# Last MLP block split into token halves, with the final norm and output stores overlapped

A Trainium2 kernel in raw Bass, reviewed for correctness before it was run.

## The reference

~~~python
import math
import jax, jax.numpy as jnp
from jax import lax
import numpy as np
D_MODEL = 1024
BATCH = 1
SEQ = 512
DEPTH = 1
CHUNK = 64
EPS = 1e-6
N_BRANCH = 3
SSD_D_INNER = D_MODEL
SSD_HEAD_DIM = 64
SSD_N_HEADS = SSD_D_INNER // SSD_HEAD_DIM
SSD_N_GROUPS = 2
SSD_HEADS_PER_GROUP = SSD_N_HEADS // SSD_N_GROUPS
SSD_D_STATE = 128
SSD_CONV = 4
SSD_CONV_DIM = SSD_D_INNER + 2 * SSD_N_GROUPS * SSD_D_STATE
ATT_HEAD_DIM = 64
ATT_N_HEADS = 8
ATT_N_KV = 2
ATT_REP = ATT_N_HEADS // ATT_N_KV
ATT_WINDOW = 128
ATT_WIN_CHUNKS = (ATT_WINDOW + CHUNK - 1) // CHUNK
ATT_BAND = (ATT_WIN_CHUNKS + 1) * CHUNK
N_BUCKETS = 32
MAX_DISTANCE = 128
POOL_WIDTH = D_MODEL // 2
POOL_WINDOWS = (2, 4, 8, 16)
POOL_GROUP = POOL_WIDTH // len(POOL_WINDOWS)
D_FF = 4 * D_MODEL
GATE_END = N_BRANCH * D_MODEL
Z_END = GATE_END + SSD_D_INNER
XBC_END = Z_END + SSD_CONV_DIM
DT_END = XBC_END + SSD_N_HEADS
Q_END = DT_END + ATT_N_HEADS * ATT_HEAD_DIM
K_END = Q_END + ATT_N_KV * ATT_HEAD_DIM
V_END = K_END + ATT_N_KV * ATT_HEAD_DIM
IN_COLS = V_END + POOL_WIDTH
kernel_name = "hybrid_ssd_swa_pool_trunk"
def rmsnorm(x, w):
    xf = x.astype(jnp.float32)
    y = xf * lax.rsqrt(jnp.mean(xf * xf, axis=-1, keepdims=True) + EPS)
    return (y * w.astype(jnp.float32)).astype(x.dtype)
def t5_buckets(rel):
    nb = N_BUCKETS // 2
    out = (rel > 0).astype(jnp.int32) * nb
    n = jnp.abs(rel)
    max_exact = nb // 2
    nf = jnp.maximum(n, 1).astype(jnp.float32)
    large = max_exact + (jnp.log(nf / max_exact) / math.log(MAX_DISTANCE / max_exact)
                         * (nb - max_exact)).astype(jnp.int32)
    large = jnp.minimum(large, nb - 1)
    return out + jnp.where(n < max_exact, n, large)
def ssd_mixer(z, xbc, dt_raw, conv_w, conv_b, dt_bias, a_log, d_skip, norm_w):
    b, s, _ = xbc.shape
    nc = s // CHUNK
    G, R, P, N = SSD_N_GROUPS, SSD_HEADS_PER_GROUP, SSD_HEAD_DIM, SSD_D_STATE
    xbc = lax.conv_general_dilated(
        xbc, conv_w[:, None, :].astype(xbc.dtype), window_strides=(1,),
        padding=[(SSD_CONV - 1, 0)], dimension_numbers=('NWC', 'WIO', 'NWC'),
        feature_group_count=SSD_CONV_DIM) + conv_b.astype(xbc.dtype)
    xbc = jax.nn.silu(xbc).astype(jnp.float32)
    xs, bm, cm = jnp.split(xbc, [SSD_D_INNER, SSD_D_INNER + G * N], axis=-1)
    xs = xs.reshape(b, nc, CHUNK, G, R, P)
    bm = bm.reshape(b, nc, CHUNK, G, N)
    cm = cm.reshape(b, nc, CHUNK, G, N)
    dt = jax.nn.softplus(dt_raw.astype(jnp.float32) + dt_bias.astype(jnp.float32))
    dt = dt.reshape(b, nc, CHUNK, G, R)
    a = -jnp.exp(a_log.astype(jnp.float32)).reshape(G, R)
    a_cs = jnp.cumsum(dt * a, axis=2)
    a_t = jnp.moveaxis(a_cs, 2, -1)
    xdt = xs * dt[..., None]
    seg = a_t[..., :, None] - a_t[..., None, :]
    causal = jnp.tril(jnp.ones((CHUNK, CHUNK), dtype=bool))
    lmat = jnp.exp(jnp.where(causal, seg, -jnp.inf))
    cb = jnp.einsum('bclgn,bcsgn->bcgls', cm, bm)
    y_diag = jnp.einsum('bcgls,bcgrls,bcsgrp->bclgrp', cb, lmat, xdt)
    decay_states = jnp.exp(a_t[..., -1:] - a_t)
    chunk_states = jnp.einsum('bclgn,bcgrl,bclgrp->bcgrpn', bm, decay_states, xdt)
    chunk_decay = jnp.exp(a_t[..., -1])
    def step(h, inp):
        st, dec = inp
        return h * dec[..., None, None] + st, h
    h0 = jnp.zeros((b, G, R, P, N), jnp.float32)
    _, prev = lax.scan(step, h0, (jnp.moveaxis(chunk_states, 1, 0),
                                  jnp.moveaxis(chunk_decay, 1, 0)))
    prev = jnp.moveaxis(prev, 0, 1)
    y_off = jnp.einsum('bclgn,bcgrpn,bcgrl->bclgrp', cm, prev, jnp.exp(a_t))
    y = y_diag + y_off + xs * d_skip.astype(jnp.float32).reshape(G, R)[..., None]
    y = y.reshape(b, s, SSD_D_INNER) * jax.nn.silu(z.astype(jnp.float32))
    yg = y.reshape(b, s, G, SSD_D_INNER // G)
    yg = yg * lax.rsqrt(jnp.mean(yg * yg, axis=-1, keepdims=True) + EPS)
    y = yg.reshape(b, s, SSD_D_INNER) * norm_w.astype(jnp.float32)
    return y.astype(z.dtype)
def swa_sink_attention(q, k, v, sinks, rel_bias):
    b, s, _ = q.shape
    nc = s // CHUNK
    G, R, Dh = ATT_N_KV, ATT_REP, ATT_HEAD_DIM
    pad = ATT_WIN_CHUNKS * CHUNK
    q = q.reshape(b, nc, CHUNK, G, R, Dh)
    def band(t):
        t = jnp.pad(t, ((0, 0), (pad, 0), (0, 0))).reshape(b, nc + ATT_WIN_CHUNKS, CHUNK, G, Dh)
        return jnp.concatenate([t[:, i:i + nc] for i in range(ATT_WIN_CHUNKS + 1)], axis=2)
    kb, vb = band(k), band(v)
    scores = jnp.einsum('bcqgrd,bckgd->bcgrqk', q, kb).astype(jnp.float32) * (Dh ** -0.5)
    qpos = jnp.arange(CHUNK, dtype=jnp.int32)
    kpos = jnp.arange(ATT_BAND, dtype=jnp.int32) - pad
    bucket = t5_buckets(kpos[None, :] - qpos[:, None])
    bias = jnp.moveaxis(rel_bias.astype(jnp.float32)[bucket], -1, 0).reshape(G, R, CHUNK, ATT_BAND)
    key_abs = jnp.arange(nc, dtype=jnp.int32)[:, None] * CHUNK + kpos[None, :]
    valid = (key_abs >= 0)[None, :, None, None, None, :]
    scores = jnp.where(valid, scores + bias, -jnp.inf)
    sink = jnp.broadcast_to(sinks.astype(jnp.float32).reshape(1, 1, G, R, 1, 1),
                            scores.shape[:-1] + (1,))
    probs = jax.nn.softmax(jnp.concatenate([scores, sink], axis=-1), axis=-1)[..., :-1]
    out = jnp.einsum('bcgrqk,bckgd->bcqgrd', probs.astype(vb.dtype), vb)
    return out.reshape(b, s, ATT_N_HEADS * Dh)
def pool_mixer(u, pool_w, pool_scale):
    b, s, _ = u.shape
    uf = u.astype(jnp.float32)
    cs = jnp.pad(jnp.cumsum(uf, axis=1), ((0, 0), (1, 0), (0, 0)))
    t = jnp.arange(s, dtype=jnp.int32)
    groups = []
    for gi, w in enumerate(POOL_WINDOWS):
        c = cs[:, :, gi * POOL_GROUP:(gi + 1) * POOL_GROUP]
        lagged = jnp.pad(c, ((0, 0), (w - 1, 0), (0, 0)))[:, :s]
        cnt = jnp.minimum(t + 1, w).astype(jnp.float32)
        groups.append((c[:, 1:] - lagged) / cnt[None, :, None]
                      - uf[:, :, gi * POOL_GROUP:(gi + 1) * POOL_GROUP])
    pooled = jnp.stack(groups, axis=2)
    mixed = jnp.einsum('bsgc,gcd->bsgd', pooled, pool_w.astype(jnp.float32))
    mixed = mixed.reshape(b, s, POOL_WIDTH) * pool_scale.astype(jnp.float32)
    return mixed.astype(u.dtype)
def setup_inputs(seed: int = 0) -> dict:
    key = jax.random.key(seed)
    ks = jax.random.split(key, 24)
    f32 = jnp.float32
    nrm = lambda k, shape, scale: jax.random.normal(k, shape, f32) * scale
    dt0 = jnp.exp(jax.random.uniform(ks[5], (DEPTH, SSD_N_HEADS), f32,
                                     math.log(1e-3), math.log(1e-1)))
    return {
        "x": nrm(ks[0], (BATCH, SEQ, D_MODEL), 1.0),
        "norm1_w": 1.0 + nrm(ks[1], (DEPTH, D_MODEL), 0.05),
        "w_in": nrm(ks[2], (DEPTH, D_MODEL, IN_COLS), D_MODEL ** -0.5),
        "ssd_conv_w": nrm(ks[3], (DEPTH, SSD_CONV, SSD_CONV_DIM), SSD_CONV ** -0.5),
        "ssd_conv_b": nrm(ks[4], (DEPTH, SSD_CONV_DIM), 0.01),
        "ssd_dt_bias": dt0 + jnp.log(-jnp.expm1(-dt0)),
        "ssd_a_log": jnp.log(jax.random.uniform(ks[6], (DEPTH, SSD_N_HEADS), f32, 1.0, 16.0)),
        "ssd_d": 1.0 + nrm(ks[7], (DEPTH, SSD_N_HEADS), 0.1),
        "ssd_norm_w": 1.0 + nrm(ks[8], (DEPTH, SSD_D_INNER), 0.05),
        "attn_sinks": nrm(ks[9], (DEPTH, ATT_N_HEADS), 0.5),
        "rel_bias": nrm(ks[10], (N_BUCKETS, ATT_N_HEADS), 0.5),
        "pool_w": nrm(ks[11], (DEPTH, len(POOL_WINDOWS), POOL_GROUP, POOL_GROUP), POOL_GROUP ** -0.5),
        "pool_scale": 1.0 + nrm(ks[12], (DEPTH, POOL_WIDTH), 0.1),
        "w_up_ssd": nrm(ks[13], (DEPTH, SSD_D_INNER, D_MODEL), SSD_D_INNER ** -0.5),
        "w_up_attn": nrm(ks[14], (DEPTH, ATT_N_HEADS * ATT_HEAD_DIM, D_MODEL), (ATT_N_HEADS * ATT_HEAD_DIM) ** -0.5),
        "w_up_pool": nrm(ks[15], (DEPTH, POOL_WIDTH, D_MODEL), POOL_WIDTH ** -0.5),
        "w_out": nrm(ks[16], (DEPTH, D_MODEL, D_MODEL), D_MODEL ** -0.5),
        "norm2_w": 1.0 + nrm(ks[17], (DEPTH, D_MODEL), 0.05),
        "w_mlp_in": nrm(ks[18], (DEPTH, D_MODEL, D_FF), D_MODEL ** -0.5),
        "w_mlp_out": nrm(ks[19], (DEPTH, D_FF, D_MODEL), D_FF ** -0.5),
        "final_norm_w": 1.0 + nrm(ks[20], (D_MODEL,), 0.05),
    }
def reference(x, norm1_w, w_in, ssd_conv_w, ssd_conv_b, ssd_dt_bias, ssd_a_log, ssd_d,
              ssd_norm_w, attn_sinks, rel_bias, pool_w, pool_scale, w_up_ssd, w_up_attn,
              w_up_pool, w_out, norm2_w, w_mlp_in, w_mlp_out, final_norm_w):
    for layer in range(DEPTH):
        h = rmsnorm(x, norm1_w[layer])
        proj = h @ w_in[layer]
        gates, z, xbc, dt_raw, q, k, v, u = jnp.split(
            proj, [GATE_END, Z_END, XBC_END, DT_END, Q_END, K_END, V_END], axis=-1)
        y_ssd = ssd_mixer(z, xbc, dt_raw, ssd_conv_w[layer], ssd_conv_b[layer],
                          ssd_dt_bias[layer], ssd_a_log[layer], ssd_d[layer], ssd_norm_w[layer])
        y_att = swa_sink_attention(q, k, v, attn_sinks[layer], rel_bias)
        y_pool = pool_mixer(u, pool_w[layer], pool_scale[layer])
        g_ssd, g_att, g_pool = jnp.split(jax.nn.sigmoid(gates), N_BRANCH, axis=-1)
        merged = (g_ssd * (y_ssd @ w_up_ssd[layer])
                  + g_att * (y_att @ w_up_attn[layer])
                  + g_pool * (y_pool @ w_up_pool[layer]))
        x = x + merged @ w_out[layer]
        h = rmsnorm(x, norm2_w[layer])
        x = x + jnp.square(jax.nn.relu(h @ w_mlp_in[layer])) @ w_mlp_out[layer]
    return rmsnorm(x, final_norm_w)
_drawn_inputs = setup_inputs
def setup_inputs(seed=0):
    import zlib
    import numpy as np
    out = dict(_drawn_inputs(seed))
    spreads = {}
    factors = {'ssd_conv_b': 8.0, 'attn_sinks': 8.0}
    for name, (base, spread) in spreads.items():
        noise = np.random.default_rng([zlib.crc32(name.encode()), seed]).standard_normal(out[name].shape)
        drawn = base * np.exp(spread * noise) if base else spread * noise
        out[name] = __import__('jax').numpy.asarray(drawn.astype(out[name].dtype))
    for name, factor in factors.items():
        out[name] = (out[name] * factor).astype(out[name].dtype)
    return out
~~~

## The kernel before

This version passed the check below.

Parts that the change does not touch are left out, as marked.

~~~python
import math
from contextlib import ExitStack
import numpy as np
import concourse.bass as bass
from concourse import mybir
F32 = mybir.dt.float32
F32R = mybir.dt.float32r
ALU = mybir.AluOpType
ACT = mybir.ActivationFunctionType
AX = mybir.AxisListType
P = 128
D, T, DFF = 1024, 512, 4096
KT = D // P
TT = T // P
EPS = 1e-6
HEADS, GROUPS, HD = 16, 2, 64
GH = HEADS // GROUPS
GW = GH * HD
XS_TILES, CONV_TILES = 8, 12
B_TILE, C_TILE = 8, 10
TAPS = 4
AH, AG, AI = 8, 2, 4
BAND = 2 * P
MASKED = -1e30
POOLS = 4
PAD = 16
SERIES = 8
SLOTS = 4
AHEAD = 2
U_K, U_V, U_CONV = 0, 1, 2
U_Q = U_CONV + CONV_TILES
U_U = U_Q + AI
U_Z = U_U + POOLS
U_GATE = U_Z + 8
N_GATE = 3 * KT
U_UP = U_GATE + N_GATE
U_OUT = U_UP + 2 * KT
U_MLP = U_OUT + KT
N_QUARTER = DFF // D
UNITS = U_MLP + 2 * KT * N_QUARTER
STEPS = 8
PER_STEP = N_GATE // STEPS
TURN_BANKS = [0, 1, 6, 7]
TURN_AT = [2, 4]
WARM_UP = 16
SQUARES_AFTER = [[], [0], [], [1], [2], [3], [4], [5, 6, 7]]
MLP_BLOCKS = [(0, 0), (0, 1), (1, 0), (0, 2), (1, 1), (0, 3), (1, 2), (1, 3)]
V_N1, V_N2, V_NF, V_NS, V_CB, V_PS, V_CW = 0, 8, 16, 24, 32, 44, 48
V_ALL = V_CW + CONV_TILES * TAPS
R_DTB, R_ALOG, R_DSKIP, R_SINK = 0, 16, 32, 48
R_ALL = R_SINK + AH
RELS = 384
def reads_before(u):
    return u if u < U_Z else u - 8 if u < U_UP else u - 8 - 2 * KT
Z_BANKS = [[4, 5, 6, 7], [0, 1, 2, 3]]
def plus(i, n):
    return n if i is None else i * SLOTS + n
def peeled(engine, b, body):
    first, last = b == 0, b == len(MLP_BLOCKS) - 1
    if first:
        for j in range(SLOTS):
            body(b, j, None)
    if last:
        for j in range(KT):
            body(b, j, None)
    else:
        with engine.Fori(1 if first else 0, KT // SLOTS) as i:
            for j in range(SLOTS):
                body(b, j, i)
def first_key_tile(s):
    return 1 if s < GROUPS else 0
def spread(t, column, pattern, partitions=P):
    a = t[0:partitions]
    return bass.AP(a.tensor, a.offset + column, [a.ap[0], *pattern])
class Order:
    def __init__(self, engine, sem):
        self.engine, self.sem, self.n = engine, sem, 0
    def after(self, instruction):
        instruction.then_inc(self.sem, 1)
        self.n += 1
        return self.n
    def wait(self, mark):
        self.engine.wait_ge(self.sem, mark)
    def link(self, instruction):
        self.wait(self.after(instruction))
def build(nc, xt, wstream, wdt, vecs, rows, relb, poolw, eye, tri, onehot, cnt, out):
    acs_dram = nc.dram_tensor("acs_scratch", (TT * HEADS, P), F32, kind="Internal").ap()
    rel_dram = nc.dram_tensor("rel_scratch", (AH, P, RELS), F32, kind="Internal").ap()
    with ExitStack() as ctx:
# ... lines 90 to 175 left out
        ps = ctx.enter_context(nc.psum_tensor("ps", [P, 8, T], F32))
        def sem(name):
            return ctx.enter_context(nc.semaphore(name))
# ... lines 179 to 212 left out
        def _(sp):
            def load_w(u):
                sp.dma_start(w_raw[:, u, :], wstream[u]).then_inc(w_loaded[u], 16)
            sp.dma_start(wdt_raw[:], wdt).then_inc(wdt_loaded, 16)
            for k in range(KT):
                sp.dma_start(x_raw[:, k, :], xt[:, k, :]).then_inc(x_loaded[k], 16)
                if k == 0 or k == 3:
                    load_w(k // 3)
            load_w(2)
            sp.dma_start(eye_sb[:], eye).then_inc(eye_loaded, 16)
            load_w(3)
            sp.dma_start(row[:], bass.AP(rows.tensor, rows.offset, [[0, P], [1, R_ALL]])).then_inc(consts_loaded, 16)
            sp.dma_start(tri_sb[:], tri).then_inc(consts_loaded, 16)
            sp.dma_start(relb_sb[0:32, :], relb).then_inc(rel_loaded, 16)
            sp.dma_start(onehot_sb[0:32, :], onehot).then_inc(rel_loaded, 16)
            sp.dma_start(cnt_sb[:], cnt).then_inc(consts_loaded, 16)
            sp.dma_start(poolw_sb[:], poolw).then_inc(consts_loaded, 16)
            main = (UNITS - SLOTS) // SLOTS
            with sp.Fori(0, main) as i:
                for j in range(SLOTS):
                    sp.wait_ge(unit_done, i * SLOTS + (j + 1))
                    sp.dma_start(w_raw[:, j, :], wstream[i * SLOTS + (SLOTS + j)]).then_inc(w_loaded[j], 16)
            for u in range(SLOTS * (main + 1), UNITS):
                sp.wait_ge(unit_done, u - SLOTS + 1)
                sp.dma_start(w_raw[:, u % SLOTS, :], wstream[u]).then_inc(w_loaded[u % SLOTS], 16)
            for n in range(KT):
                sp.wait_ge(out_ready, n + 1)
                sp.dma_start(out[:, n, :], y_out[:, n, :]).then_inc(out_stored, 16)
            sp.wait_ge(out_stored, 16 * KT)
        @block.tensor
        def _(pe):
            def passes(bank, whi, wlo, hi, lo, start, stop):
                pe.matmul(bank, whi, hi, start=start, stop=False)
                pe.matmul(bank, whi, lo, start=False, stop=False)
                return pe.matmul(bank, wlo, hi, start=False, stop=stop)
            def tile_passes(u, k, bank, hi, lo):
                w = slice(k * P, (k + 1) * P)
                return passes(ps[:, bank, :], w_hi[:, u % SLOTS, w], w_lo[:, u % SLOTS, w], hi[:, k, :], lo[:, k, :],
                              k == 0, k == KT - 1)
            def unit(u, i, bank, hi, lo, before=None):
                pe.wait_ge(w_ready, plus(i, u + 1))
                for k in range(KT):
                    if before:
                        before(k)
                    mm = tile_passes(u, k, bank, hi, lo)
                mm.then_inc(unit_done, 1)
            def projection(u, hi, lo, i=None, before=None):
                n = reads_before(u)
                if n >= 2:
                    pe.wait_ge(acc_read, plus(i, n - 1))
                unit(u, i, n % 2, hi, lo, before)
            def column_sums(n, squares):
                pe.wait_ge(sq_read, (KT - 1) * n)
                for c in range(TT):
                    tok = slice(c * P, (c + 1) * P)
                    pe.matmul(ps[:, 2, tok], msum[:, tok], ones[:], start=(c == 0), stop=False)
                pe.wait_ge(sq_ready, KT * n)
                for c in range(TT):
                    tok = slice(c * P, (c + 1) * P)
                    mm = pe.matmul(ps[:, 2, tok], squares[:, tok], ones[:], start=False, stop=(c == TT - 1))
                mm.then_inc(ms_ready, 1)
            def spread_rinv(n):
                pe.wait_ge(diag_ready, n)
                pe.matmul(ps[:, 2, :], ones[:], diag.rearrange("p c q -> p (c q)"), start=True, stop=True)\
                    .then_inc(rinv_ps, 1)
            pe.wait_ge(set_ready, 1)
            for _ in range(WARM_UP):
                pe.matmul(ps[:, 7, 0:P], ones[:], ones[:], start=True, stop=True)
            for tiles_k in (range(0, KT // 2), range(KT // 2, KT)):
                pe.wait_ge(wdt_ready, 1)
                for k in tiles_k:
                    pe.wait_ge(xl_ready, k + 1)
                    pe.matmul(ps[0:2 * HEADS, 4, :], wdt_hl[:, k, :], xh[:, k, :], start=(k == 0), stop=False)
                    mm = pe.matmul(ps[0:2 * HEADS, 4, :], wdt_hl[:, k, :], xl[:, k, :], start=False, stop=(k == KT - 1))
                if k == KT - 1:
                    mm.then_inc(dt_ps, 1)
                for u in (U_K, U_V):
                    pe.wait_ge(w_ready, u + 1)
                    for k in tiles_k:
                        if u == U_V and k == KT - 2:
                            spread_rinv(1)
                        mm = tile_passes(u, k, u, xh, xl)
                    if k == KT - 1:
                        mm.then_inc(unit_done, 1)
                        if u == U_K:
                            column_sums(1, sq[:, 1, :])
            pe.wait_ge(eye_loaded, 16)
            pe.wait_ge(dt_read, 1)
            for c in range(TT):
                mm = pe.transpose(ps[:, 5, c * 2 * HEADS:(c + 1) * 2 * HEADS], dt_fm[0:2 * HEADS, c * P:(c + 1) * P],
                                  eye_sb[0:2 * HEADS, 0:2 * HEADS])
            mm.then_inc(dt_t_ready, 1)
            with pe.Fori(0, CONV_TILES // SLOTS) as i:
                for j in range(SLOTS):
                    projection(U_CONV + j, xh, xl, i)
            pe.wait_ge(rel_loaded, 32)
            pe.matmul(ps[0:AH, 3, 0:RELS], relb_sb[0:32, :], onehot_sb[0:32, :], start=True, stop=True)\
                .then_inc(rel_ps, 1)
            for j in range(AI):
                projection(U_Q + j, xh, xl)
                if j == 0:
                    for c in range(TT):
                        mm = pe.transpose(ps[:, 6, c * P:(c + 1) * P], v_fm[:, c * P:(c + 1) * P], eye_sb[:])
                    mm.then_inc(v_tp, 1)
                    pe.wait_ge(dta_ready, 1)
                    pe.matmul(ps[:, 7, 0:TT * HEADS], tri_sb[:], dta.rearrange("p c h -> p (c h)"),
                              start=True, stop=True).then_inc(acs_ps, 1)
                if j == 2:
                    pe.wait_ge(acs_ready, 1)
# ... lines 322 to 325 left out
            def att_a(s):
# ... lines 327 to 329 left out
                for i in range(AI):
                    col = (i % 2) * BAND
                    mm = pe.matmul(ps[:, 4 + i // 2, col + first:col + BAND], q_sb[half, i, j * P:(j + 1) * P],
                                   k_sb[half, (j - 1) * P + first:(j + 1) * P], start=True, stop=True)
                mm.then_inc(att_s, 1)
            def att_b(s):
                pe.wait_ge(att_p, s + 1)
# ... lines 337 to 340 left out
                for kt in range(first_key_tile(s), 2):
                    for i in range(AI):
                        mm = pe.transpose(ps[:, 6 + kt, i * P:(i + 1) * P], probs[:, i, kt * P:(kt + 1) * P], eye_sb[:])
                mm.then_inc(att_pt, 1)
            def att_c(s):
                j, g = divmod(s, 2)
                half = slice(g * HD, (g + 1) * HD)
                pe.wait_ge(att_pt_ready, s + 1)
                for kt in range(first_key_tile(s), 2):
                    mm = pe.matmul(ps[half, 6, :], v_sb[:, j - 1 + kt, half], probs_t[:, kt].rearrange("p i q -> p (i q)"),
                                   start=(kt == first_key_tile(s)), stop=(kt == 1))
                mm.then_inc(att_o, 1)
            for half in range(2):
                before = [(dt_read, 1), (acs_t_ready, 1), (v_ready, 1), (acs_ready, 1)] if half == 0 else [
                    (acc_read, reads_before(U_Z - 1)), (acc_read, reads_before(U_Z - 1) + 1),
                    (rinv_ready, 1), (rel_ready, 1)]
                for j in range(4):
# ... lines 358 to 361 left out
                    if half == 1 and j == 3:
                        att_b(0)
                    pe.wait_ge(w_ready, u + 1)
                    for c in range(TT):
                        if j == 0:
# ... lines 367 to 373 left out
                        if j == 3 and c < TT - 1:
                            mm.then_inc(z_ps, 1)
                    mm.then_inc(unit_done, 1)
            def ssd_a(s):
                c, g = divmod(s, 2)
# ... lines 379 to 387 left out
                pe.matmul(ps[:, 3, 0:P], conv[:, B_TILE + g, tok], conv[:, C_TILE + g, tok],
                          start=True, stop=True).then_inc(ssd_in, 1)
            def ssd_b(s):
                c, g = divmod(s, 2)
# ... lines 392 to 397 left out
                for h in range(GH):
                    mm = pe.matmul(ps[:, 4, h * HD:(h + 1) * HD], abc[:, s % 2, h, :], xdt[:, h * HD:(h + 1) * HD],
                                   start=True, stop=True)
                mm.then_inc(ssd_out, 1)
            for s in range(STEPS):
                u = U_GATE + PER_STEP * s
# ... lines 404 to 417 left out
            def turn(tiles_f):
                for f in tiles_f:
                    if f >= len(TURN_BANKS):
                        pe.wait_ge(yl_ready, f - len(TURN_BANKS) + 1)
                    for c in range(TT):
                        mm = pe.transpose(ps[:, TURN_BANKS[f % 4], c * P:(c + 1) * P], y_sb[:, c, f * P:(f + 1) * P],
                                          eye_sb[:])
                    mm.then_inc(yt_ps, 1)
            pe.wait_ge(ssd_read, STEPS)
            for n in range(KT):
                u = U_UP + n
                pe.wait_ge(w_ready, u + 1)
                if n >= 2:
                    pe.wait_ge(up_read, n - 1)
                for part, (hi, lo) in enumerate([(ah, al), (ph, pl[:, :, PAD:])]):
                    if n == 0:
                        pe.wait_ge(branch_ready, 4 * (part + 1))
                    for k in range(4):
                        w = slice((4 * part + k) * P, (4 * part + k + 1) * P)
                        mm = passes(ps[:, 2 + 2 * part + n % 2, :], w_hi[:, u % SLOTS, w], w_lo[:, u % SLOTS, w],
                                    hi[:, k, :], lo[:, k, :], k == 0, k == 3)
                mm.then_inc(unit_done, 1)
                if n == TURN_AT[0]:
                    pe.wait_ge(acc_read, reads_before(U_UP - 1) + 1)
                    pe.wait_ge(ysc_ready, STEPS)
                    turn(range(4))
# ... lines 444 to 446 left out
            with pe.Fori(0, KT // SLOTS) as i:
                for j in range(SLOTS):
                    pe.wait_ge(up_read, plus(i, KT + j - 1))
                    unit(U_UP + KT + j, i, 6 + j % 2, xh, xl)
            with pe.Fori(0, KT // SLOTS) as i:
                for j in range(SLOTS):
                    projection(U_OUT + j, mh, ml, i, (lambda k: pe.wait_ge(ml_ready, k + 1)) if j == 0 else None)
            for b, (second, quarter) in enumerate(MLP_BLOCKS):
                base = U_MLP + KT * b
                if second:
                    pe.wait_ge(hl_ready, KT * (quarter + 1))
                    hi, lo = hh[:, quarter % 2], hl[:, quarter % 2]
                else:
                    hi, lo = xh, xl
                if b == 0:
                    projection(base, hi, lo, before=lambda k: pe.wait_ge(xl_ready, KT + k + 1))
                    column_sums(2, sq2[:, 1, :])
                    projection(base + 1, hi, lo, before=lambda k: spread_rinv(2) if k == KT // 2 else None)
                    for j in range(2, SLOTS):
                        projection(base + j, hi, lo)
                with pe.Fori(1 if b == 0 else 0, KT // SLOTS) as i:
                    for j in range(SLOTS):
                        projection(base + j, hi, lo, i)
            column_sums(3, sq2[:, 1, :])
            spread_rinv(3)
        @block.scalar
        def _(act):
            def wait(signal, value):
                act.wait_ge(signal, value)
                act.wait_ge(set_ready, 1)
            def split(u, i=None):
                slot, rounds = u % SLOTS, u // SLOTS + 1
                if u >= UNITS:
                    return
                act.wait_ge(w_loaded[slot], 16 * rounds if i is None else i * 16 + 16 * rounds)
                nc.scalar.copy(w_hi[:, slot, :], w_raw[:, slot, :]).then_inc(w_hi_ready, 1)
            def rms(n):
                act.wait_ge(ms_ready, n)
                nc.scalar.activation(std[:], ps[:, 2, :].rearrange("p (c q) -> p c q", c=TT)[:, :, 0], ACT.Sqrt, bias=eps[:],
                                     scale=1.0 / D).then_inc(rms_ready, 1)
            def copy_rinv(n):
                act.wait_ge(rinv_ps, n)
                nc.scalar.copy(rinv[:], ps[:, 2, :]).then_inc(rinv_ready, 1)
            def load_abc(s):
                act.dma_start(abc[:, s % 2], bass.AP(acs_dram.tensor, acs_dram.offset + s * GH * P, [[0, P], [1, GH * P]]))\
                    .then_inc(abc_loaded[s % 2], 16)
            def chunk_decay(s):
                act.wait_ge(abc_loaded[s % 2], 16 * (s // 2 + 1))
                nc.scalar.activation(dec[:, s % 2, :], abc[:, s % 2, :, P - 1], ACT.Exp).then_inc(dec_ready, 1)
            act.dma_start(vec[:], vecs).then_inc(vec_loaded, 16)
            act.wait_ge(set_ready, 1)
            nc.scalar.activation(std[:, 0:1], eps[:], ACT.Sqrt)
            act.wait_ge(wdt_loaded, 16)
            nc.scalar.copy(wdt_hl[:, :, 0:HEADS], wdt_raw[:]).then_inc(wdt_hi_ready, 1)
            act.wait_ge(vec_loaded, 16)
            for k in range(KT):
# ... lines 503 to 507 left out
                for f in SQUARES_AFTER[k]:
                    if f >= 2:
                        act.wait_ge(sq_read, f - 1)
                    nc.scalar.activation(sq[:, f % 2, :], x_raw[:, f, :], ACT.Square).then_inc(sq_ready, 1)
            act.wait_ge(dt_ps, 1)
            nc.scalar.copy(dt_fm[0:2 * HEADS, :], ps[0:2 * HEADS, 4, :]).then_inc(dt_read, 1)
# ... lines 514 to 522 left out
            def silu(n, j, i=None):
                wait(cacc_done, plus(i, n + 1))
                nc.scalar.activation(conv[:, plus(i, n), :], cacc[:, j % 2, :], ACT.Silu).then_inc(conv_ready, 1)
            def conv_unit(j, i=None):
                split(U_CONV + AHEAD + j, i)
                if i is not None or j > 0:
                    silu(j - 1, j - 1, i)
                wait(acc_read, plus(i, reads_before(U_CONV + j) + 1))
                nc.scalar.activation(cacc[:, j % 2, :], pre[:, j % 2, 3:3 + T], ACT.Identity,
                                     bias=vec[:, bass.ts(plus(i, 0) + (V_CB + j), 1)],
# ... lines 533 to 540 left out
            for j in range(AI):
                split(U_Q + AHEAD + j)
                if j == 0:
                    act.wait_ge(rel_ps, 1)
                    nc.scalar.copy(relv_sb[0:AH, :], ps[0:AH, 3, 0:RELS]).then_inc(rel_ready, 1)
                    act.wait_ge(rel_ready, 1)
                    act.dma_start(rel_dram, spread(relv_sb, 0, [[0, P], [1, RELS]], AH)).then_inc(rel_stored, 16)
                if j == 1:
                    act.wait_ge(v_tp, 1)
# ... lines 550 to 578 left out
            for half in range(2):
                for j in range(4):
# ... lines 581 to 586 left out
                    if j == 3:
                        for c in range(TT):
                            if c < TT - 1:
                                act.wait_ge(z_ps, (TT - 1) * half + c + 1)
                            else:
                                act.wait_ge(unit_done, U_Z + 4 * half + 4)
                            nc.scalar.activation(y_sb[:, c, half * T:(half + 1) * T], ps[:, Z_BANKS[half][c], :],
                                                 ACT.Silu, scale=rtok[:, c:c + 1]).then_inc(z_read, 1)
            def gate(n):
                act.wait_ge(acc_read, reads_before(U_GATE + n) + 1)
                nc.scalar.activation(gates[:, n, :], gates[:, n, :], ACT.Tanh, scale=0.5).then_inc(gate_ready, 1)
            def att_output(s):
                j, g = divmod(s, 2)
# ... lines 600 to 606 left out
            for s in range(STEPS):
# ... lines 608 to 617 left out
                if s % 2:
                    act.wait_ge(pool_mm, s // 2 + 1)
                    nc.scalar.activation(u_sb[:, s // 2, PAD:], ps[:, 7, :], ACT.Identity,
                                         scale=vec[:, V_PS + s // 2:V_PS + s // 2 + 1]).then_inc(pool_done, 1)
                if last:
                    act.wait_ge(att_done, STEPS)
# ... lines 624 to 642 left out
            for n in range(KT):
                split(U_UP + n + AHEAD)
                if n == 0:
                    act.wait_ge(ssq_ready, STEPS)
                    nc.scalar.activation(rstd[:], ssq[:], ACT.Sqrt, bias=eps[:], scale=1.0 / GW).then_inc(std_ready, 1)
                if n - 1 in TURN_AT:
                    for f in range(4 * TURN_AT.index(n - 1), 4 * TURN_AT.index(n - 1) + 4):
                        act.wait_ge(yt_ps, f + 1)
                        nc.scalar.activation(xh[:, f, :], ps[:, TURN_BANKS[f % 4], :], ACT.Identity,
                                             scale=vec[:, V_NS + f:V_NS + f + 1]).then_inc(yh_ready, 1)
            act.wait_ge(unit_done, U_UP + KT)
            act.dma_start(x2[:], xt).then_inc(x2_loaded, 16)
            with act.Fori(0, KT // SLOTS) as i:
                for j in range(SLOTS):
                    n = i * SLOTS + j
                    split(U_UP + KT + AHEAD + j, i)
                    wait(merged, n + 1)
                    nc.scalar.activation(mh[:, n, :], gates[:, n, :], ACT.Copy, scale=0.5).then_inc(mh_ready, 1)
            with act.Fori(0, KT // SLOTS) as i:
                for j in range(SLOTS):
                    n = i * SLOTS + j
                    split(U_OUT + j + AHEAD, i)
                    act.wait_ge(sq_read, plus(i, KT + j - 2))
                    wait(acc_read, plus(i, reads_before(U_OUT + j) + 1))
                    nc.scalar.activation(xh[:, n, :], x2[:, n, :], ACT.Identity, scale=vec[:, bass.ts(n + V_N2, 1)])\
                        .then_inc(x2h_ready, 1)
                    nc.scalar.activation(sq2[:, j % 2, :], x2[:, n, :], ACT.Square).then_inc(sq_ready, 1)
            def hidden(u, j, i, quarter):
                act.wait_ge(acc_read, plus(i, reads_before(u) + 1))
                nc.scalar.activation(hid[:, j % 2, :], relu[:, j % 2, :], ACT.Square).then_inc(hid_ready, 1)
                wait(hid_ready, plus(i, KT * quarter + j + 1))
                nc.scalar.copy(hh[:, quarter % 2, plus(i, j), :], hid[:, j % 2, :]).then_inc(hh_ready, 1)
            def mlp_unit(b, j, i):
                second, quarter = MLP_BLOCKS[b]
                base, last = U_MLP + KT * b, b == len(MLP_BLOCKS) - 1
                split(base + j + AHEAD, i)
                if b == 0 and i is None and j == 0:
                    rms(2)
                    copy_rinv(2)
                if last:
                    act.wait_ge(acc_read, plus(i, reads_before(base + j) + 1))
                    wait(sq_read, plus(i, 2 * (KT - 1) + j - 1))
                    nc.scalar.activation(sq2[:, j % 2, :], x2[:, plus(i, j), :], ACT.Square).then_inc(sq_ready, 1)
                elif not second:
                    hidden(base + j, j, i, quarter)
            for b in range(len(MLP_BLOCKS)):
                peeled(act, b, mlp_unit)
            rms(3)
        @block.vector
        def _(dve):
            own = Order(dve, dve_own)
            def split(u, i=None):
                slot = u % SLOTS
                if u >= UNITS:
                    return
                dve.wait_ge(w_hi_ready, plus(i, u + 1))
                dve.tensor_tensor(w_lo[:, slot, :], w_raw[:, slot, :], w_hi[:, slot, :].bitcast(F32), ALU.subtract)\
                    .then_inc(w_ready, 1)
            def result(u, i=None):
                dve.wait_ge(unit_done, plus(i, u + 1))
                return ps[:, reads_before(u) % 2, :]
            def sum_square(norm, k, buffer):
                if k < KT - 1:
                    dve.wait_ge(sq_ready, KT * norm + k + 1)
                    if k == 0:
                        dve.tensor_copy(msum[:], buffer).then_inc(sq_read, 1)
                    else:
                        dve.wait_ge(sq_read, (KT - 1) * norm + k)
                        dve.tensor_tensor(msum[:], msum[:], buffer, ALU.add).then_inc(sq_read, 1)
            def invert_rms(n):
                dve.wait_ge(rms_ready, n)
                own.link(dve.reciprocal(rtok[:], std[:]))
                dve.tensor_tensor(diag[:], spread(eye_sb, 0, [[0, TT], [1, P]]), spread(rtok, 0, [[1, TT], [0, P]]),
                                  ALU.mult).then_inc(diag_ready, 1)
            dve.memset(ones[:], 1.0)
            dve.memset(eps[:], EPS)
            dve.memset(pre[:, :, 0:3], 0.0).then_inc(set_ready, 1)
            dve.wait_ge(wdt_hi_ready, 1)
            dve.tensor_tensor(wdt_hl[:, :, HEADS:], wdt_raw[:], wdt_hl[:, :, 0:HEADS].bitcast(F32), ALU.subtract)\
                .then_inc(wdt_ready, 1)
            dve.wait_ge(vec_loaded, 16)
            for k in range(KT):
                dve.wait_ge(xh_ready, k + 1)
                dve.scalar_tensor_tensor(out=xl[:, k, :], in0=x_raw[:, k, :], scalar=vec[:, V_N1 + k:V_N1 + k + 1],
                                         in1=xh[:, k, :].bitcast(F32), op0=ALU.mult, op1=ALU.subtract).then_inc(xl_ready, 1)
                if k == 0 or k == 3:
                    split(k // 3)
            split(2)
            dve.wait_ge(eye_loaded, 16)
            invert_rms(1)
            dve.wait_ge(rinv_ready, 1)
            dve.tensor_tensor(k_sb[:], result(U_K), rinv[:], ALU.mult).then_inc(acc_read, 1)
            dve.tensor_tensor(v_fm[:], result(U_V), rinv[:], ALU.mult).then_inc(acc_read, 1)
            split(3)
            by_head = [[0, TT], [1, HEADS]]
# ... lines 738 to 742 left out
            own.link(dve.tensor_tensor(s1[:], s1[:], spread(rtok, 0, [[1, TT], [0, HEADS]]), ALU.mult))
            dve.tensor_tensor(sx[:], s1[:], spread(row, R_DTB, by_head), ALU.add).then_inc(dt_x, 1)
            dve.wait_ge(dt_exp, 1)
            own.link(dve.tensor_scalar(s1[:], se[:], 2.0, None, ALU.add))
# ... lines 747 to 758 left out
            with dve.Fori(0, CONV_TILES // SLOTS) as i:
                for j in range(SLOTS):
                    u, b = U_CONV + j, j % 2
                    dve.tensor_tensor(pre[:, b, 3:3 + T], result(u, i), rinv[:], ALU.mult).then_inc(acc_read, 1)
                    split(u + AHEAD, i)
                    dve.wait_ge(cacc_ready, plus(i, j + 1))
                    for tap in (2, 1, 0):
                        if tap < 2:
                            dve.wait_ge(taps_done, i * (2 * SLOTS) + (2 * j + 2 - tap))
                        ins = dve.scalar_tensor_tensor(
                            out=cacc[:, b, :], in0=pre[:, b, tap:tap + T],
                            scalar=vec[:, bass.ts(i * (SLOTS * TAPS) + (V_CW + TAPS * j + tap), 1)],
                            in1=cacc[:, b, :], op0=ALU.mult, op1=ALU.add)
                        ins.then_inc(cacc_done if tap == 0 else taps_done, 1)
            for j in range(AI):
                dve.tensor_tensor(q_sb[:, j, :], result(U_Q + j), rinv[:], ALU.mult).then_inc(acc_read, 1)
                split(U_Q + j + AHEAD)
                if j == 1:
# ... lines 777 to 783 left out
            for j in range(POOLS):
                dve.tensor_tensor(u_sb[:, j, PAD:], result(U_U + j), rinv[:], ALU.mult).then_inc(acc_read, 1)
                split(U_U + j + AHEAD)
            def gate(n):
                if n == N_GATE - 3:
                    dve.wait_ge(pooled, POOLS)
                dve.tensor_tensor(gates[:, n, :], result(U_GATE + n), rinv[:], ALU.mult).then_inc(acc_read, 1)
            def att_scores(s):
                g, first = s % 2, P * first_key_tile(s)
# ... lines 793 to 818 left out
            def ssd_operands(s):
# ... lines 820 to 826 left out
                dve.wait_ge(exp_ready, s + 1)
                own.wait(cb)
                own.link(dve.tensor_tensor(head(xwd), head(xdt), spread(abc, (s % 2) * GH * P + P - 1, [[P, GH], [0, HD]]),
                                           ALU.mult))
# ... lines 831 to 853 left out
            def branch_lo(n):
                dve.wait_ge(branch_hi, n + 1)
                src, hi, lo = (q_sb[:, n, :], ah[:, n, :], al[:, n, :]) if n < AI else (
                    u_sb[:, n - AI, PAD:], ph[:, n - AI, :], pl[:, n - AI, PAD:])
                dve.tensor_tensor(lo, src, hi.bitcast(F32), ALU.subtract).then_inc(branch_ready, 1)
            dve.wait_ge(eacs_ready, 1)
            dve.wait_ge(z_read, 2 * TT)
# ... lines 861 to 887 left out
            for s in range(STEPS):
                c, g = divmod(s, 2)
                y = y_sb[:, c, g * GW:(g + 1) * GW]
                dve.tensor_scalar(y, y, rstd[:, s:s + 1], None, ALU.mult).then_inc(ysc_ready, 1)
            def gated(n, bank):
                return dve.scalar_tensor_tensor(out=gates[:, n, :], in0=gates[:, n, :], scalar=1.0, in1=ps[:, bank, :],
                                                op0=ALU.add, op1=ALU.mult)
            dve.wait_ge(gate_ready, N_GATE)
            for n in range(KT):
                if n > 0:
                    split(U_UP + n + AHEAD)
                if n - 1 in TURN_AT:
                    for f in range(4 * TURN_AT.index(n - 1), 4 * TURN_AT.index(n - 1) + 4):
                        dve.wait_ge(yh_ready, f + 1)
                        dve.scalar_tensor_tensor(out=xl[:, f, :], in0=ps[:, TURN_BANKS[f % 4], :],
                                                 scalar=vec[:, V_NS + f:V_NS + f + 1], in1=xh[:, f, :].bitcast(F32),
                                                 op0=ALU.mult, op1=ALU.subtract).then_inc(yl_ready, 1)
                dve.wait_ge(unit_done, U_UP + n + 1)
                gated(n + KT, 2 + n % 2)
                gated(n + 2 * KT, 4 + n % 2).then_inc(up_read, 1)
                dve.wait_ge(up_read, n + 1)
                dve.tensor_tensor(gates[:, n + KT, :], gates[:, n + KT, :], gates[:, n + 2 * KT, :], ALU.add)
            with dve.Fori(0, KT // SLOTS) as i:
                for j in range(SLOTS):
                    u, tile = U_UP + KT + j, plus(i, j)
                    split(u + AHEAD, i)
                    dve.wait_ge(unit_done, plus(i, u + 1))
                    gated(tile, 6 + j % 2).then_inc(up_read, 1)
                    dve.wait_ge(up_read, plus(i, KT + j + 1))
                    dve.tensor_tensor(gates[:, tile, :], gates[:, tile, :], gates[:, plus(i, j + KT), :], ALU.add)\
                        .then_inc(merged, 1)
                    dve.wait_ge(mh_ready, plus(i, j + 1))
                    dve.scalar_tensor_tensor(out=ml[:, tile, :], in0=gates[:, tile, :], scalar=0.5,
                                             in1=mh[:, tile, :].bitcast(F32), op0=ALU.mult, op1=ALU.subtract)\
                        .then_inc(ml_ready, 1)
            dve.wait_ge(x2_loaded, 16)
            def residual(u, j, i=None):
                tile = x2[:, plus(i, j), :]
                dve.tensor_tensor(tile, tile, result(u, i), ALU.add).then_inc(acc_read, 1)
            for j in range(KT):
                split(U_OUT + j + AHEAD)
# ... lines 929 to 933 left out
            def mlp_unit(b, j, i):
# ... lines 935 to 937 left out
                if b == 0 and j == 0 and i is None:
                    invert_rms(2)
                    dve.wait_ge(rinv_ready, 2)
                if second:
                    residual(base + j, j, i)
                    if last:
                        sum_square(2, j, sq2[:, j % 2, :])
                else:
                    dve.scalar_tensor_tensor(out=relu[:, j % 2, :], in0=result(base + j, i), scalar=0.0, in1=rinv[:],
                                             op0=ALU.max, op1=ALU.mult).then_inc(acc_read, 1)
                    dve.wait_ge(hh_ready, plus(i, KT * quarter + j + 1))
                    dve.tensor_tensor(hl[:, quarter % 2, plus(i, j), :], hid[:, j % 2, :],
                                      hh[:, quarter % 2, plus(i, j), :].bitcast(F32), ALU.subtract).then_inc(hl_ready, 1)
            for b in range(len(MLP_BLOCKS)):
                peeled(dve, b, mlp_unit)
            invert_rms(3)
            dve.wait_ge(rinv_ps, 3)
            for n in range(KT):
                dve.scalar_tensor_tensor(out=y_out[:, n, :], in0=x2[:, n, :], scalar=vec[:, V_NF + n:V_NF + n + 1],
                                         in1=ps[:, 2, :], op0=ALU.mult, op1=ALU.mult).then_inc(out_ready, 1)
        @block.gpsimd
        def _(pool):
            own = Order(pool, pool_own)
            pool.memset(u_sb[:, :, 0:PAD], 0.0)
            pool.memset(pool_s[0][:, 0:PAD], 0.0)
            pool.memset(pool_s[1][:, 0:PAD], 0.0).then_inc(pads_ready, 1)
            pool.wait_ge(pads_ready, 1)
            for k in range(KT - 1):
                pool.wait_ge(sq_ready, k + 1)
                if k == 0:
                    pool.tensor_copy(msum[:], sq[:, 0, :]).then_inc(sq_read, 1)
                else:
                    pool.wait_ge(sq_read, k)
                    pool.tensor_tensor(msum[:], msum[:], sq[:, k % 2, :], ALU.add).then_inc(sq_read, 1)
            pool.wait_ge(consts_loaded, 16 * 4)
            def segments(s):
# ... lines 974 to 978 left out
            def pooling(n):
                pool.wait_ge(acc_read, reads_before(U_U + n) + 1)
                src = u_sb[:, n]
                for level in range(n + 1):
# ... lines 983 to 1002 left out
def kernel(x, norm1_w, w_in, ssd_conv_w, ssd_conv_b, ssd_dt_bias, ssd_a_log, ssd_d, ssd_norm_w, attn_sinks, rel_bias,
# ... lines 1004 to 1042 left out
    args = [nc.dram_tensor(n, a.shape, mybir.dt.from_np(a.dtype), kind="ExternalInput").ap() for n, a in arrays.items()]
    out = nc.dram_tensor("out", (P, KT, T), F32, kind="ExternalOutput").ap()
# ... lines 1045 to 1048 left out
~~~

## The change

The last four units of the final MLP block are computed in two token halves of 256 columns. The first half's sum of squares, inverse RMS, scaling and stores can then run while the tensor engine still works on the second half. The helpers for column sums, RMS and spreading take a bank and a tile range, and the one for inversion a tile range, so the two halves use PSUM banks 2 and 3. Outputs leave in eight stores of two tiles by half a row.

~~~diff
--- before.py
+++ after.py
@@ -60,14 +60,23 @@
     if first:
         for j in range(SLOTS):
             body(b, j, None)
     if last:
-        for j in range(KT):
+        for j in range(SLOTS):
             body(b, j, None)
     else:
         with engine.Fori(1 if first else 0, KT // SLOTS) as i:
             for j in range(SLOTS):
                 body(b, j, i)
+HALF = T // 2
+U_TAIL = UNITS - SLOTS
+def tail(h, j):
+    return h * SLOTS + j - SLOTS
+def sums_before(h, j):
+    return 2 * (KT - 1) + (j if j < SLOTS else SLOTS + h * (SLOTS - 1) + j - SLOTS)
+HALF_TILES = [range(0, TT // 2), range(TT // 2, TT)]
+def tokens(h):
+    return slice(h * HALF, (h + 1) * HALF)
 def first_key_tile(s):
     return 1 if s < GROUPS else 0
 def spread(t, column, pattern, partitions=P):
     a = t[0:partitions]
@@ -234,11 +243,12 @@
                     sp.dma_start(w_raw[:, j, :], wstream[i * SLOTS + (SLOTS + j)]).then_inc(w_loaded[j], 16)
             for u in range(SLOTS * (main + 1), UNITS):
                 sp.wait_ge(unit_done, u - SLOTS + 1)
                 sp.dma_start(w_raw[:, u % SLOTS, :], wstream[u]).then_inc(w_loaded[u % SLOTS], 16)
-            for n in range(KT):
-                sp.wait_ge(out_ready, n + 1)
-                sp.dma_start(out[:, n, :], y_out[:, n, :]).then_inc(out_stored, 16)
+            for h in range(2):
+                for n in range(0, KT, 2):
+                    sp.wait_ge(out_ready, h * KT + n + 2)
+                    sp.dma_start(out[:, n:n + 2, tokens(h)], y_out[:, n:n + 2, tokens(h)]).then_inc(out_stored, 16)
             sp.wait_ge(out_stored, 16 * KT)
         @block.tensor
         def _(pe):
             def passes(bank, whi, wlo, hi, lo, start, stop):
@@ -260,22 +270,23 @@
                 n = reads_before(u)
                 if n >= 2:
                     pe.wait_ge(acc_read, plus(i, n - 1))
                 unit(u, i, n % 2, hi, lo, before)
-            def column_sums(n, squares):
-                pe.wait_ge(sq_read, (KT - 1) * n)
-                for c in range(TT):
+            def column_sums(squares, added, squared, bank=2, tiles_c=range(TT)):
+                pe.wait_ge(sq_read, added)
+                for c in tiles_c:
                     tok = slice(c * P, (c + 1) * P)
-                    pe.matmul(ps[:, 2, tok], msum[:, tok], ones[:], start=(c == 0), stop=False)
-                pe.wait_ge(sq_ready, KT * n)
-                for c in range(TT):
+                    pe.matmul(ps[:, bank, tok], msum[:, tok], ones[:], start=(c == tiles_c[0]), stop=False)
+                pe.wait_ge(sq_ready, squared)
+                for c in tiles_c:
                     tok = slice(c * P, (c + 1) * P)
-                    mm = pe.matmul(ps[:, 2, tok], squares[:, tok], ones[:], start=False, stop=(c == TT - 1))
+                    mm = pe.matmul(ps[:, bank, tok], squares[:, tok], ones[:], start=False, stop=(c == tiles_c[-1]))
                 mm.then_inc(ms_ready, 1)
-            def spread_rinv(n):
+            def spread_rinv(n, bank=2, tiles_c=range(TT)):
                 pe.wait_ge(diag_ready, n)
-                pe.matmul(ps[:, 2, :], ones[:], diag.rearrange("p c q -> p (c q)"), start=True, stop=True)\
-                    .then_inc(rinv_ps, 1)
+                a, b = tiles_c[0], tiles_c[-1] + 1
+                pe.matmul(ps[:, bank, a * P:b * P], ones[:], diag[:, a:b, :].rearrange("p c q -> p (c q)"),
+                          start=True, stop=True).then_inc(rinv_ps, 1)
             pe.wait_ge(set_ready, 1)
             for _ in range(WARM_UP):
                 pe.matmul(ps[:, 7, 0:P], ones[:], ones[:], start=True, stop=True)
             for tiles_k in (range(0, KT // 2), range(KT // 2, KT)):
@@ -294,9 +305,9 @@
                         mm = tile_passes(u, k, u, xh, xl)
                     if k == KT - 1:
                         mm.then_inc(unit_done, 1)
                         if u == U_K:
-                            column_sums(1, sq[:, 1, :])
+                            column_sums(sq[:, 1, :], KT - 1, KT)
             pe.wait_ge(eye_loaded, 16)
             pe.wait_ge(dt_read, 1)
             for c in range(TT):
                 mm = pe.transpose(ps[:, 5, c * 2 * HEADS:(c + 1) * 2 * HEADS], dt_fm[0:2 * HEADS, c * P:(c + 1) * P],
@@ -459,17 +470,38 @@
                 else:
                     hi, lo = xh, xl
                 if b == 0:
                     projection(base, hi, lo, before=lambda k: pe.wait_ge(xl_ready, KT + k + 1))
-                    column_sums(2, sq2[:, 1, :])
+                    column_sums(sq2[:, 1, :], 2 * (KT - 1), 2 * KT)
                     projection(base + 1, hi, lo, before=lambda k: spread_rinv(2) if k == KT // 2 else None)
                     for j in range(2, SLOTS):
                         projection(base + j, hi, lo)
-                with pe.Fori(1 if b == 0 else 0, KT // SLOTS) as i:
+                if b < len(MLP_BLOCKS) - 1:
+                    with pe.Fori(1 if b == 0 else 0, KT // SLOTS) as i:
+                        for j in range(SLOTS):
+                            projection(base + j, hi, lo, i)
+                else:
                     for j in range(SLOTS):
-                        projection(base + j, hi, lo, i)
-            column_sums(3, sq2[:, 1, :])
-            spread_rinv(3)
+                        projection(base + j, hi, lo)
+            def final_sums(h):
+                column_sums(sq2[:, 1, :], sums_before(h, KT - 1), 2 * KT + SLOTS + tail(h, KT), 2 + h, HALF_TILES[h])
+            for h in range(2):
+                for j in range(SLOTS, KT):
+                    n = reads_before(U_TAIL) + tail(h, j)
+                    pe.wait_ge(acc_read, n - 1)
+                    pe.wait_ge(w_ready, U_TAIL + j - SLOTS + 1)
+                    slot = (U_TAIL + j - SLOTS) % SLOTS
+                    for k in range(KT):
+                        w = slice(k * P, (k + 1) * P)
+                        mm = passes(ps[:, n % 2, tokens(h)], w_hi[:, slot, w], w_lo[:, slot, w],
+                                    hi[:, k, tokens(h)], lo[:, k, tokens(h)], k == 0, k == KT - 1)
+                    mm.then_inc(unit_done, 1)
+                    if h == 1 and j == SLOTS:
+                        final_sums(0)
+                    if h == 1 and j == SLOTS + 1:
+                        spread_rinv(3, 2, HALF_TILES[0])
+            final_sums(1)
+            spread_rinv(4, 3, HALF_TILES[1])
         @block.scalar
         def _(act):
             def wait(signal, value):
                 act.wait_ge(signal, value)
@@ -479,12 +511,13 @@
                 if u >= UNITS:
                     return
                 act.wait_ge(w_loaded[slot], 16 * rounds if i is None else i * 16 + 16 * rounds)
                 nc.scalar.copy(w_hi[:, slot, :], w_raw[:, slot, :]).then_inc(w_hi_ready, 1)
-            def rms(n):
+            def rms(n, bank=2, tiles_c=range(TT)):
                 act.wait_ge(ms_ready, n)
-                nc.scalar.activation(std[:], ps[:, 2, :].rearrange("p (c q) -> p c q", c=TT)[:, :, 0], ACT.Sqrt, bias=eps[:],
-                                     scale=1.0 / D).then_inc(rms_ready, 1)
+                some = slice(tiles_c[0], tiles_c[-1] + 1)
+                sums = ps[:, bank, :].rearrange("p (c q) -> p c q", c=TT)[:, some, 0]
+                nc.scalar.activation(std[:, some], sums, ACT.Sqrt, bias=eps[:], scale=1.0 / D).then_inc(rms_ready, 1)
             def copy_rinv(n):
                 act.wait_ge(rinv_ps, n)
                 nc.scalar.copy(rinv[:], ps[:, 2, :]).then_inc(rinv_ready, 1)
             def load_abc(s):
@@ -679,16 +712,25 @@
                 if b == 0 and i is None and j == 0:
                     rms(2)
                     copy_rinv(2)
                 if last:
-                    act.wait_ge(acc_read, plus(i, reads_before(base + j) + 1))
-                    wait(sq_read, plus(i, 2 * (KT - 1) + j - 1))
-                    nc.scalar.activation(sq2[:, j % 2, :], x2[:, plus(i, j), :], ACT.Square).then_inc(sq_ready, 1)
+                    act.wait_ge(acc_read, reads_before(base + j) + 1)
+                    act.wait_ge(sq_read, sums_before(0, j) - 1)
+                    nc.scalar.activation(sq2[:, j % 2, :], x2[:, j, :], ACT.Square).then_inc(sq_ready, 1)
                 elif not second:
                     hidden(base + j, j, i, quarter)
             for b in range(len(MLP_BLOCKS)):
                 peeled(act, b, mlp_unit)
-            rms(3)
+            for h in range(2):
+                for j in range(SLOTS, KT):
+                    if h == 0:
+                        split(U_TAIL + j - SLOTS + AHEAD)
+                    act.wait_ge(acc_read, reads_before(U_TAIL) + tail(h, j) + 1)
+                    act.wait_ge(sq_read, sums_before(h if j >= SLOTS + 2 else 0, j - 2) + 1)
+                    nc.scalar.activation(sq2[:, j % 2, tokens(h)], x2[:, j, tokens(h)], ACT.Square).then_inc(sq_ready, 1)
+                    if h == 1 and j == SLOTS:
+                        rms(3, 2, HALF_TILES[0])
+            rms(4, 3, HALF_TILES[1])
         @block.vector
         def _(dve):
             own = Order(dve, dve_own)
             def split(u, i=None):
@@ -708,13 +750,14 @@
                         dve.tensor_copy(msum[:], buffer).then_inc(sq_read, 1)
                     else:
                         dve.wait_ge(sq_read, (KT - 1) * norm + k)
                         dve.tensor_tensor(msum[:], msum[:], buffer, ALU.add).then_inc(sq_read, 1)
-            def invert_rms(n):
+            def invert_rms(n, tiles_c=range(TT)):
+                a, count = tiles_c[0], len(tiles_c)
                 dve.wait_ge(rms_ready, n)
-                own.link(dve.reciprocal(rtok[:], std[:]))
-                dve.tensor_tensor(diag[:], spread(eye_sb, 0, [[0, TT], [1, P]]), spread(rtok, 0, [[1, TT], [0, P]]),
-                                  ALU.mult).then_inc(diag_ready, 1)
+                own.link(dve.reciprocal(rtok[:, a:a + count], std[:, a:a + count]))
+                dve.tensor_tensor(diag[:, a:a + count, :], spread(eye_sb, 0, [[0, count], [1, P]]),
+                                  spread(rtok, a, [[1, count], [0, P]]), ALU.mult).then_inc(diag_ready, 1)
             dve.memset(ones[:], 1.0)
             dve.memset(eps[:], EPS)
             dve.memset(pre[:, :, 0:3], 0.0).then_inc(set_ready, 1)
             dve.wait_ge(wdt_hi_ready, 1)
@@ -949,13 +992,36 @@
                     dve.tensor_tensor(hl[:, quarter % 2, plus(i, j), :], hid[:, j % 2, :],
                                       hh[:, quarter % 2, plus(i, j), :].bitcast(F32), ALU.subtract).then_inc(hl_ready, 1)
             for b in range(len(MLP_BLOCKS)):
                 peeled(dve, b, mlp_unit)
-            invert_rms(3)
-            dve.wait_ge(rinv_ps, 3)
-            for n in range(KT):
-                dve.scalar_tensor_tensor(out=y_out[:, n, :], in0=x2[:, n, :], scalar=vec[:, V_NF + n:V_NF + n + 1],
-                                         in1=ps[:, 2, :], op0=ALU.mult, op1=ALU.mult).then_inc(out_ready, 1)
+            def finish(h, tiles_n):
+                dve.wait_ge(rinv_ps, 3 + h)
+                for n in tiles_n:
+                    dve.scalar_tensor_tensor(out=y_out[:, n, tokens(h)], in0=x2[:, n, tokens(h)],
+                                             scalar=vec[:, V_NF + n:V_NF + n + 1], in1=ps[:, 2 + h, tokens(h)],
+                                             op0=ALU.mult, op1=ALU.mult).then_inc(out_ready, 1)
+            for h in range(2):
+                for j in range(SLOTS, KT):
+                    if h == 0:
+                        split(U_TAIL + j - SLOTS + AHEAD)
+                    number = tail(h, j)
+                    dve.wait_ge(unit_done, U_TAIL + number + 1)
+                    tile = x2[:, j, tokens(h)]
+                    dve.tensor_tensor(tile, tile, ps[:, (reads_before(U_TAIL) + number) % 2, tokens(h)], ALU.add)\
+                        .then_inc(acc_read, 1)
+                    if j < KT - 1:
+                        dve.wait_ge(sq_ready, 2 * KT + SLOTS + number + 1)
+                        dve.wait_ge(sq_read, sums_before(h, j))
+                        dve.tensor_tensor(msum[:, tokens(h)], msum[:, tokens(h)], sq2[:, j % 2, tokens(h)], ALU.add)\
+                            .then_inc(sq_read, 1)
+                    if h == 1 and j == SLOTS:
+                        invert_rms(3, HALF_TILES[0])
+                    if h == 1 and j == SLOTS + 1:
+                        finish(0, range(KT // 2))
+                    if h == 1 and j == SLOTS + 2:
+                        finish(0, range(KT // 2, KT))
+            invert_rms(4, HALF_TILES[1])
+            finish(1, range(KT))
         @block.gpsimd
         def _(pool):
             own = Order(pool, pool_own)
             pool.memset(u_sb[:, :, 0:PAD], 0.0)
~~~

## The check

The check is the build for the chip, then a run in the instruction-level simulator with its race detector on. The run must end, and the outputs must be finite and agree with the reference within bounds. The ways it can end:

A. it passes
B. a data race: two accesses to the same memory (SBUF, PSUM or DRAM) that nothing orders, a PSUM bank conflict among them
C. a semaphore race: a wait that different increments can meet, or an increment or clear that is not ordered with a wait and can change what the wait sees
D. deadlock or hang: instructions wait on each other for ever, whether the build finds the cycle, the simulator stops, or the run times out
E. NaN or inf turns up in an output or on the way
F. wrong values: finite, but they differ from the reference by more than the check allows
G. a read of memory that was never written or still holds another tile's data, or an access out of bounds
H. the build refuses the kernel: no space, an operand or instruction that the hardware rules do not allow, or a check of the builder such as low-precision accumulation
I. the chip stops the program with an error

## The review, before the run

The constants come first. `UNITS` is 142, `U_TAIL` is 138 and `reads_before(U_TAIL)` is 114. `tail(h, j)` runs 0..3 and then 4..7.

**Weights.** The last block's four full units split 136..139, and the tail adds `split(140)` and `split(141)` only under `h == 0`. The slots used are 2, 3, 0, 1, which matches `(U_TAIL + j - SLOTS) % SLOTS`. The second half rereads the slots and nothing reloads them. SP's last loads wait for `unit_done` 137 and 138, so the extra increments up to 146 disturb nothing. Safe.

**Accumulator banks 0 and 1.** Tail matmul n waits for `acc_read >= n - 1`, which is the read of n-2, the last user of that bank. DVE waits for `U_TAIL + number + 1`, 139..146, and PE gives exactly those counts. Each half-width group opens with `start=True` and closes before the bank is used again. Clearing the written-bits of the whole bank therefore harms no open group.

**`sq_read`.** It stands at 14 after two norms and 18 after j=0..3. It reaches 21 after half 0 and 24 after half 1. `sums_before(0, 7)` is 21 and `sums_before(1, 7)` is 24, as `final_sums` needs.

**`sq_ready`.** It goes 16, 20, 24, 28. `2 * KT + SLOTS + tail(h, KT)` gives 24 and 28. DVE's sums wait for 21..23 and 25..27. All agree.

**`sq2` reuse.** ACT waits for 17, 18, 19, 20 in half 0, each the sum that last read that buffer. In half 1 it waits for 17 and 18, because those columns were last read by the sums of j=2 and j=3. It then waits for 22 and 23. PE's read of `sq2[:, 1, 0:256]` for half 0 is never overwritten. `msum` halves are disjoint while PE reads one and DVE adds to the other.

**Banks 2 and 3.** In each half the first column-sum matmul clears the bits, and the second tile overwrites where they are clear. ACT reads columns 0 and 128, or 256 and 384, all written. `spread_rinv` follows `rms_ready`, then `diag_ready`. `finish(0)` reads bank 2 while PE writes only banks 0, 1 and 3. Bank 3's old readers, the up-projection gating, finished long before, through `up_read`.

**Deadlock.** At h=1, j=4 PE needs only half-0 sums and squares for `final_sums(0)`. ACT's `rms(3)` follows its j=4 square. DVE's `invert_rms(3)` follows its j=4 sum. PE's `spread_rinv(3)` follows its j=5 matmuls, which need `acc_read` 118, reached in half 0. DVE's `finish(0)` follows its j=5 sum. PE's j=7 needs 120, which DVE's j=5 read gives before `finish`. No cycle.

**Final operands.** `diag`, `rtok` and `std` are addressed by tile, and `spread(rtok, a, ...)` starts at the right column. The last half-0 residual reaches `finish(0)` in order through `acc_read`, the ACT square, PE, `ms_ready`, `rms_ready` and `rinv_ps`. Half 1 has the same chain, ending at `rinv_ps` 4.

**Stores.** `out_ready` reaches 16 and SP waits for 2, 4, ..., 16. Eight DMAs of 16 give 128, which equals `16 * KT`. A half-0 store can overlap DVE writing the other columns of the same tiles. The bytes are disjoint, so this is safe under byte-exact tracking.

**Earlier norms.** `column_sums(sq[:, 1, :], KT - 1, KT)` and the second call reproduce the old counts. Default tile ranges keep the old access patterns.

**Numerics.** Each column sees the same products and the same k order. The squares are also added in the same order.

**Least trust.** `finish(0)` writes `y_out[:, n, tokens(h)]` while PE still reads `hh[:, 1]`, `hl[:, 1]`, `w_hi` and `w_lo` for h=1, j=6 and 7. Before the change, `y_out` was written only after all matmuls. The allocations are not shown, and the sizes imply shared storage. If `y_out` lay over one of those operands it would race. Over `xh`, `xl`, `hh[:, 0]`, `hl[:, 0]` or any early-phase buffer it is free, because the last block reads index 1 only.

Chances: A 82%, B 9%, C 1%, D 2%, E 1%, F 2%, G 1%, H 2%, I 0%.

Forecast: A.

## The result

The version passed the check.

## Which parts matter

Each of these was run through the same check:

- the change without its part at lines 683 to 690 (from `act.wait_ge(acc_read, plus(i, reads_before(base + j) + 1))`) of the kernel before: deadlocked ("DeadlockException: Deadlock detected! / simulate(): machine quiescent with 8 timeline(s) still parked — deadlock: /   core 0 I-206: parked on SemWait { wait: SyncWait { sync_type: semaphore, id: 199, ant_name: Some("out_ready"), wait_mode: sem_ge_imm, wait_value: Some(2), wait_reg: None }, receive_overhead_ns: 0 }")
- the change without its part at lines 712 to 957 (from `def invert_rms(n):`) of the kernel before: deadlocked ("DeadlockException: Deadlock detected! / simulate(): machine quiescent with 15 timeline(s) still parked — deadlock: /   core 0 I-206: parked on SemWait { wait: SyncWait { sync_type: semaphore, id: 199, ant_name: Some("out_ready"), wait_mode: sem_ge_imm, wait_value: Some(2), wait_reg: None }, receive_overhead_ns: 0 }")

## Why

The tail rests on hand-numbered semaphores and on keeping two 256-column halves apart. The numbers below are counted from the printed code: `UNITS` is 142, `U_TAIL` is 138 and `reads_before(U_TAIL)` is 114.

**Banks 0 and 1.** Tail group n (114 to 121) waits with `pe.wait_ge(acc_read, n - 1)`, so the residual add that read group n-2 from the same bank is done. The vector engine reads only after `unit_done` 139 to 146, the exact counts of the tail's eight groups. A wait of `n - 2` would let the matmul write a bank still being read (not run).

**`sq_read` and `sq_ready`.** `sq_read` goes 14, 18, 21, 24, because the tile `KT - 1` of each half goes straight to the tensor engine and is never added to `msum`. `sums_before` has `h * (SLOTS - 1)` for this reason. With `h * SLOTS` the second half would wait for counts that never come (not run). `sq_ready` goes 16, 20, 24, 28, and `2 * KT + SLOTS + tail(h, KT)` gives 24 and 28.

**`sq2` reuse across halves.** At h=1 the scalar engine waits for 17 and 18 at j=4 and j=5. That suffices because columns 256 to 511 were last read by the full-width sums of j=2 and j=3. Half 0's last square stays in columns 0 to 255, which h=1 never writes, so `final_sums(0)` can still read it after h=1 squares have begun.

**Banks 2 and 3.** The first matmuls of `final_sums(1)` wait, beyond the tensor engine's earlier waits, only for `sq_read` 24. The vector engine raises that at h=1, j=6, before `finish(0, range(KT // 2, KT))` in code order. That call reads bank 2. With bank 2 for both halves, nothing would order those matmuls against its reads. The argument `2 + h` removes the conflict (the one-bank form was not run).

**Order inside h=1.** The vector engine adds and sums j=4 and only then calls `invert_rms(3, ...)`. The scalar engine squares j=4 and only then calls `rms(3, ...)`. If `invert_rms(3, ...)` stood before the j=4 add, the vector engine would wait for `rms_ready` 3. The scalar engine would wait for `acc_read` 119, which that add raises (not run).

**Stores.** Eight stores of 16 give 128, equal to `16 * KT`, so the final wait covers all of them.

**The runs with a part left out.** Both deadlocked, and the printed wait is the sync engine's first store wait, `out_ready` at 2. The rest is traced from code.

- Without the scalar engine's tail, splits stop at unit 139, so `w_hi_ready` stops at 140. The vector engine's first tail split, for unit 140, waits for 141. It stands before the vector engine's tail adds and `finish` calls, so no output becomes ready.
- Without the vector engine's part, its old `invert_rms(3)` follows the four full units and waits for `rms_ready` 3. The scalar engine's `rms(3, 2, HALF_TILES[0])` lies behind its first tail wait on `acc_read`, for 115. Only the removed adds would raise that.

These runs show that the shortened `peeled` and the scalar and vector engines' tails must go together. They do not test any single count, bank choice or buffer wait.

**Not settled.** The SBUF allocations are not printed. `finish(0, ...)` writes `y_out` while the second half's matmuls still read `hh`, `hl` and the weights. The pass with the race detector on shows no conflict found there; it does not show where `y_out` lies. Whether the overlap saves time is not shown.

## On a chip

The pass compares values and ordering but shows no time, so whether the overlap shortens the run on a chip is open, and nothing shown measures it. The half-width sums need the first matmul to clear the written-bits of its bank so that the second column tile overwrites; the Trainium skill's page "PSUM — Partial Sum Buffer" reports that clearing as measured on trn2, and reports accesses to different banks at once as clean.

## The review in hindsight

The forecast of A was right. The deciding work was the counting: `sq_read` 14, 18, 21, 24 and `sq_ready` 16, 20, 24, 28 against `sums_before` and `tail`. With it went the step "In half 1 it waits for 17 and 18, because those columns were last read by the sums of j=2 and j=3". That step explains the low wait values, which look wrong at first sight. The deadlock paragraph followed each engine's own order through h=1, and the pass agrees with it.

The review put its doubt on where `y_out` lies. The allocation lines are left out, so it could not close that. One flaw there: "the sizes imply shared storage" is stated without any sum of sizes.

On bank 3 it checked the old readers and noted that `finish(0)` reads bank 2 while PE writes other banks, but it did not show that with one bank those accesses would be unordered. The early wait of `final_sums(1)` for `sq_read` 24, ahead of the later `finish(0, ...)` reads, would have shown that.

## What to carry to other kernels

When a loop's last trips are moved out into a separate tail, check that every engine's copy of the loop is shortened and every tail supplies the increments that the other engines' tails wait for; leaving out one engine's tail here deadlocked the kernel. A printed wait such as `out_ready` at 2 can be the far end of the chain, so trace back to the first increment that is never made. When work is split into halves, recount each semaphore over both halves.
